# Late expert gate/up weight loads split into quarters on reused projection semaphores, and the order of two ScalarE steps in the attention loop

A Trainium2 kernel in raw Bass, reviewed for correctness before it was run.

## The reference

~~~python
import jax, jax.numpy as jnp
from jax import lax
import numpy as np
D_MODEL = 1024
BATCH = 1
SEQ = 512
DEPTH = 1
CHUNK = 64
Q_BLOCK = 128
EPS = 1e-6
GLA_HEADS = 4
GLA_DK = D_MODEL // 2 // GLA_HEADS
GLA_DV = D_MODEL // GLA_HEADS
GLA_GATE_RANK = 16
GLA_GATE_TEMP = 16.0
DSA_HEADS = 8
DSA_HEAD_DIM = 128
IDX_HEADS = 8
IDX_DIM = 64
TOPK_MAX = 256
N_GROUPS = 4
EXPERTS_PER_GROUP = 8
N_EXPERTS = N_GROUPS * EXPERTS_PER_GROUP
TOP_K_EXPERTS = 2
EXPERT_HIDDEN = D_MODEL // 2
GLA_QK_W = GLA_HEADS * GLA_DK
GLA_V_W = GLA_HEADS * GLA_DV
DSA_W = DSA_HEADS * DSA_HEAD_DIM
IN_SPLITS = (GLA_QK_W, GLA_QK_W, GLA_V_W, GLA_GATE_RANK, GLA_V_W,
             DSA_W, DSA_W, DSA_W, IDX_HEADS * IDX_DIM, IDX_DIM, IDX_HEADS,
             D_MODEL, D_MODEL)
IN_WIDTH = sum(IN_SPLITS)
kernel_name = "hybrid_gla_dsa_hiermoe_block"
def rms_norm(x, g):
    xf = x.astype(jnp.float32)
    y = xf * lax.rsqrt(jnp.mean(xf * xf, axis=-1, keepdims=True) + EPS)
    return y * g.astype(jnp.float32)
def layer_norm(x, g, b):
    xf = x.astype(jnp.float32)
    mu = jnp.mean(xf, axis=-1, keepdims=True)
    var = jnp.mean(jnp.square(xf - mu), axis=-1, keepdims=True)
    return (xf - mu) * lax.rsqrt(var + EPS) * g.astype(jnp.float32) + b.astype(jnp.float32)
def split_cols(z):
    offsets = [int(o) for o in np.cumsum(IN_SPLITS)[:-1]]
    return jnp.split(z, offsets, axis=-1)
def gla_branch(q, k, v, a_lr, r, w_a2, b_a, norm_g):
    B, S, _ = q.shape
    nc = S // CHUNK
    f32 = jnp.float32
    q = q.astype(f32).reshape(B, nc, CHUNK, GLA_HEADS, GLA_DK) * (GLA_DK ** -0.5)
    k = k.astype(f32).reshape(B, nc, CHUNK, GLA_HEADS, GLA_DK)
    v = v.astype(f32).reshape(B, nc, CHUNK, GLA_HEADS, GLA_DV)
    log_a = jax.nn.log_sigmoid((a_lr @ w_a2 + b_a).astype(f32)) / GLA_GATE_TEMP
    log_a = log_a.reshape(B, nc, CHUNK, GLA_HEADS, GLA_DK)
    cum = jnp.cumsum(log_a, axis=2)
    cum_end = cum[:, :, -1:]
    k_dec = k * jnp.exp(cum_end - cum)
    chunk_decay = jnp.exp(cum_end[:, :, 0])
    xs = (jnp.moveaxis(q, 1, 0), jnp.moveaxis(k_dec, 1, 0),
          jnp.moveaxis(v, 1, 0), jnp.moveaxis(chunk_decay, 1, 0))
    def step(state, inp):
        qc, kc, vc, dc = inp
        state = dc[..., None] * state + jnp.einsum('bchk,bchv->bhkv', kc, vc)
        out = jnp.einsum('bchk,bhkv->bchv', qc, state)
        return state, out
    s0 = jnp.zeros((B, GLA_HEADS, GLA_DK, GLA_DV), f32)
    _, o = lax.scan(step, s0, xs)
    o = jnp.moveaxis(o, 0, 1).reshape(B, S, GLA_HEADS, GLA_DV)
    o = rms_norm(o, norm_g)
    o = o * jax.nn.silu(r.astype(f32).reshape(B, S, GLA_HEADS, GLA_DV))
    return o.reshape(B, S, GLA_V_W)
def dsa_branch(q, k, v, qi, ki, wi, q_norm_g, k_norm_g, ln_g, ln_b):
    B, S, _ = q.shape
    f32 = jnp.float32
    topk = min(TOPK_MAX, S // 4)
    nb = S // Q_BLOCK
    q = rms_norm(q.reshape(B, S, DSA_HEADS, DSA_HEAD_DIM), q_norm_g)
    k = rms_norm(k.reshape(B, S, DSA_HEADS, DSA_HEAD_DIM), k_norm_g)
    v = v.astype(f32).reshape(B, S, DSA_HEADS, DSA_HEAD_DIM)
    qi = qi.astype(f32).reshape(B, S, IDX_HEADS, IDX_DIM)
    ki = layer_norm(ki, ln_g, ln_b)
    wi = wi.astype(f32) * (IDX_HEADS ** -0.5)
    key_chunk = jnp.arange(S) // CHUNK
    gather = jax.vmap(lambda arr, ids: arr[ids])
    def block(i):
        start = i * Q_BLOCK
        qb = lax.dynamic_slice_in_dim(q, start, Q_BLOCK, axis=1)
        qib = lax.dynamic_slice_in_dim(qi, start, Q_BLOCK, axis=1)
        wib = lax.dynamic_slice_in_dim(wi, start, Q_BLOCK, axis=1)
        q_chunk = (start + jnp.arange(Q_BLOCK)) // CHUNK
        admissible = key_chunk[None, :] <= q_chunk[:, None]
        idx_logits = jnp.einsum('bqhd,bsd->bqhs', qib, ki) * (IDX_DIM ** -0.5)
        score = jnp.einsum('bqh,bqhs->bqs', wib, jax.nn.relu(idx_logits))
        score = jnp.where(admissible[None], score, -jnp.inf)
        top_val, top_idx = lax.top_k(score, topk)
        valid = jnp.isfinite(top_val)
        k_sel = gather(k, top_idx)
        v_sel = gather(v, top_idx)
        logits = jnp.einsum('bqhd,bqkhd->bqhk', qb, k_sel) * (DSA_HEAD_DIM ** -0.5)
        logits = jnp.where(valid[:, :, None, :], logits, -jnp.inf)
        p = jax.nn.softmax(logits, axis=-1)
        return jnp.einsum('bqhk,bqkhd->bqhd', p, v_sel)
    o = lax.map(block, jnp.arange(nb))
    return jnp.moveaxis(o, 0, 1).reshape(B, S, DSA_W)
def hier_moe(h, w_rg, b_rg, w_re, b_re, w_gate, w_up, w_down):
    B, S, D = h.shape
    f32 = jnp.float32
    t = h.reshape(B * S, D)
    g_prob = jax.nn.softmax((t @ w_rg + b_rg).astype(f32), axis=-1)
    g_idx = jnp.argmax(g_prob, axis=-1)
    g_w = jnp.take_along_axis(g_prob, g_idx[:, None], axis=1)
    e_logits = (t @ w_re + b_re).astype(f32).reshape(B * S, N_GROUPS, EXPERTS_PER_GROUP)
    e_logits = jnp.take_along_axis(e_logits, g_idx[:, None, None], axis=1)[:, 0]
    e_prob = jax.nn.softmax(e_logits, axis=-1)
    top_p, top_e = lax.top_k(e_prob, TOP_K_EXPERTS)
    top_w = g_w * top_p / jnp.sum(top_p, axis=-1, keepdims=True)
    expert_ids = g_idx[:, None] * EXPERTS_PER_GROUP + top_e
    gates = jnp.einsum('tk,tke->te', top_w,
                       jax.nn.one_hot(expert_ids, N_EXPERTS, dtype=f32))
    y = jnp.zeros((B * S, D), f32)
    for e in range(N_EXPERTS):
        hid = jax.nn.silu(t @ w_gate[e]) * (t @ w_up[e])
        y = y + gates[:, e:e + 1] * (hid @ w_down[e]).astype(f32)
    return y.reshape(B, S, D)
def setup_inputs(seed: int = 0) -> dict:
    key = jax.random.key(seed)
    ks = jax.random.split(key, 24)
    f32 = jnp.float32
    L, D, F = DEPTH, D_MODEL, EXPERT_HIDDEN
    def nrm(k, shape, scale):
        return jax.random.normal(k, shape, f32) * scale
    return {
        "x": nrm(ks[0], (BATCH, SEQ, D), 1.0),
        "norm1_g": 1.0 + nrm(ks[1], (L, D), 0.05),
        "w_in": nrm(ks[2], (L, D, IN_WIDTH), D ** -0.5),
        "gla_w_a2": nrm(ks[3], (L, GLA_GATE_RANK, GLA_QK_W), GLA_GATE_RANK ** -0.5),
        "gla_b_a": nrm(ks[4], (L, GLA_QK_W), 0.02),
        "gla_norm_g": 1.0 + nrm(ks[5], (L, GLA_DV), 0.05),
        "dsa_q_norm_g": 1.0 + nrm(ks[6], (L, DSA_HEAD_DIM), 0.05),
        "dsa_k_norm_g": 1.0 + nrm(ks[7], (L, DSA_HEAD_DIM), 0.05),
        "idx_k_ln_g": 1.0 + nrm(ks[8], (L, IDX_DIM), 0.05),
        "idx_k_ln_b": nrm(ks[9], (L, IDX_DIM), 0.02),
        "w_branch_gla": nrm(ks[10], (L, GLA_V_W, D), GLA_V_W ** -0.5),
        "w_branch_dsa": nrm(ks[11], (L, DSA_W, D), DSA_W ** -0.5),
        "w_out": nrm(ks[12], (L, D, D), D ** -0.5),
        "norm2_g": 1.0 + nrm(ks[13], (L, D), 0.05),
        "w_router_group": nrm(ks[14], (L, D, N_GROUPS), D ** -0.5),
        "b_router_group": nrm(ks[15], (L, N_GROUPS), 0.01),
        "w_router_expert": nrm(ks[16], (L, D, N_EXPERTS), D ** -0.5),
        "b_router_expert": nrm(ks[17], (L, N_EXPERTS), 0.01),
        "w_exp_gate": nrm(ks[18], (L, N_EXPERTS, D, F), D ** -0.5),
        "w_exp_up": nrm(ks[19], (L, N_EXPERTS, D, F), D ** -0.5),
        "w_exp_down": nrm(ks[20], (L, N_EXPERTS, F, D), F ** -0.5),
    }
def reference(x, norm1_g, w_in, gla_w_a2, gla_b_a, gla_norm_g, dsa_q_norm_g, dsa_k_norm_g,
              idx_k_ln_g, idx_k_ln_b, w_branch_gla, w_branch_dsa, w_out, norm2_g,
              w_router_group, b_router_group, w_router_expert, b_router_expert,
              w_exp_gate, w_exp_up, w_exp_down):
    dt = x.dtype
    for l in range(DEPTH):
        h = rms_norm(x, norm1_g[l]).astype(dt)
        z = h @ w_in[l]
        (gq, gk, gv, ga, gr, dq, dk, dv, iq, ik, iw, gate_a, gate_b) = split_cols(z)
        o_gla = gla_branch(gq, gk, gv, ga, gr, gla_w_a2[l], gla_b_a[l], gla_norm_g[l]).astype(dt)
        o_dsa = dsa_branch(dq, dk, dv, iq, ik, iw, dsa_q_norm_g[l], dsa_k_norm_g[l],
                           idx_k_ln_g[l], idx_k_ln_b[l]).astype(dt)
        mix = (jax.nn.sigmoid(gate_a) * (o_gla @ w_branch_gla[l])
               + jax.nn.sigmoid(gate_b) * (o_dsa @ w_branch_dsa[l]))
        x = x + mix @ w_out[l]
        h2 = rms_norm(x, norm2_g[l]).astype(dt)
        x = x + hier_moe(h2, w_router_group[l], b_router_group[l], w_router_expert[l],
                         b_router_expert[l], w_exp_gate[l], w_exp_up[l], w_exp_down[l]).astype(dt)
    return x
_drawn_inputs = setup_inputs
def setup_inputs(seed=0):
    import zlib
    import numpy as np
    out = dict(_drawn_inputs(seed))
    spreads = {}
    factors = {'gla_b_a': 5.175,
     'dsa_q_norm_g': 3.841,
     'dsa_k_norm_g': 3.947,
     'idx_k_ln_b': 3.817,
     'b_router_group': 31.508,
     'b_router_expert': 5.509}
    for name, (base, spread) in spreads.items():
        noise = np.random.default_rng([zlib.crc32(name.encode()), seed]).standard_normal(out[name].shape)
        drawn = base * np.exp(spread * noise) if base else spread * noise
        out[name] = __import__('jax').numpy.asarray(drawn.astype(out[name].dtype))
    for name, factor in factors.items():
        out[name] = (out[name] * factor).astype(out[name].dtype)
    return out
~~~

## The kernel before

This version passed the check below.

Parts that the change does not touch are left out, as marked.

~~~python
from contextlib import ExitStack
import numpy as np
import concourse.bass as bass
from concourse import mybir
ALU = mybir.AluOpType
ACT = mybir.ActivationFunctionType
F32 = mybir.dt.float32
F32R = mybir.dt.float32r
BF16 = mybir.dt.bfloat16
I32 = mybir.dt.int32
U32 = mybir.dt.uint32
AX = mybir.AxisListType.X
P = 128
CHUNK = 64
EPS = 1e-6
GATE_TEMP = 16.0
TOPK_MAX = 256
TOP_E = 2
SLOTS = 48
WIDE = 64
NEG = -1.0e30
TAKEN = -3.0e38
PIECE = 4096
class Steps:
    def __init__(self, eng, sem, base=0):
        self.eng, self.sem, self.base, self.n = eng, sem, base, 0
    def did(self, instruction):
        instruction.then_inc(self.sem, 1)
        self.n += 1
        return self.n
    def settle(self, n=None):
        self.eng.wait_ge(self.sem, self.base + (self.n if n is None else n))
def encoder_block(nc, x, norm1_g, w_in, gla_w_a2, gla_b_a, gla_norm_g, dsa_q_norm_g, dsa_k_norm_g,
                  idx_k_ln_g, idx_k_ln_b, w_branch_gla, w_branch_dsa, w_out, norm2_g,
                  w_router_group, b_router_group, w_router_expert, b_router_expert,
                  w_exp_gate, w_exp_up, w_exp_down, out):
    _, S, D = x.shape
    RANK = gla_w_a2.shape[1]
    DK = D // 2 // 4
    DV = gla_norm_g.shape[1]
    GH = D // DV
    HD = dsa_q_norm_g.shape[1]
    H = D // HD
    ID = idx_k_ln_g.shape[1]
    G = w_router_group.shape[2]
    NE = w_router_expert.shape[2]
    EPG = NE // G
    F = w_exp_gate.shape[3]
    IH = (w_in.shape[2] - (2 * GH * DK + 2 * D + RANK + 3 * D + ID + 2 * D)) // (ID + 1)
    TOPK = min(TOPK_MAX, S // 4)
    T = S // P
    K = D // P
    NCH = S // CHUNK
    BLK = 512
    HALF = F // 2
# ... lines 56 to 58 left out
    O_GQ, O_GK, O_GV, O_GA, O_GR, O_DQ, O_DK, O_DV, O_IQ, O_IK, O_IW, O_SA, O_SB = offs[:13]
    assert O_DK == O_DQ + D and O_SB == O_SA + D
    PAIRS = S * TOP_E
    MORE = (PAIRS - 1) // SLOTS
    ROWS = MORE * SLOTS
    PAIRS_E = NE // 2
    MAX_TILES = (S - 1) // SLOTS + 1
# ... lines 66 to 71 left out
    x2_rows = nc.dram_tensor("x2_rows", (S, D), F32).ap()
    row_token = nc.dram_tensor("row_token", (ROWS, 2), I32).ap()
# ... lines 74 to 77 left out
    with ExitStack() as ctx:
        def sem(name):
            return ctx.enter_context(nc.semaphore(name))
        def sb(name, shape, dt=F32):
            return ctx.enter_context(nc.sbuf_tensor(name, shape, dt))
# ... lines 83 to 95 left out
        GATE_HI, GATE_LO, GATE_HI_AGAIN, GATE_ROWS = 0, 32, 64, 96
# ... lines 97 to 100 left out
        bank = [ctx.enter_context(nc.psum_tensor(f"bank{i}", [P, 512], F32)) for i in range(8)]
        def piece(i, n=1, words=None, off=0):
            return arena[:, i * PIECE + off:i * PIECE + off + (words or n * PIECE - off)]
        def piece_r(i, words=PIECE, off=0):
# ... lines 105 to 107 left out
        PAIR = PIECE // 2
# ... lines 109 to 122 left out
        AT, BT = [piece(i).rearrange("p (k t) -> p k t", k=K) for i in (9, 10)]
# ... lines 124 to 131 left out
        SMALL = ID + 32 + IH
# ... lines 133 to 160 left out
        R = len(ring)
# ... lines 162 to 250 left out
        names = """setup_done g1_loaded wsm_loaded small_loaded ms_ready xn_ready xT_ready hT_hi_ready hT_lo_ready
            wsm_hi_ready wsm_lo_ready whi_ready wlo_ready AT_hi_ready AT_lo_ready BT_hi_ready BT_lo_ready
            wout_loaded wout_hi_ready mix_hi_ready mix_lo_ready acc_ready small_ready ki_evicted small_evicted ki_norm_step
            kiT_ready wi_ps wi_ready idx_logit_ready relu_ready relu_used qk_sq_ready qk_sq_lo_ready qk_ms_ready
# ... lines 255 to 267 left out
        x_loaded = [sem(f"x_loaded{i}") for i in range(T)]
        w_loaded = [sem(f"w_loaded{i}") for i in range(8)]
        wgu_loaded = [sem(f"wgu_loaded{i}") for i in range(R)]
        wdn_loaded = [sem(f"wdn_loaded{i}") for i in range(3)]
        xg_loaded = [sem(f"xg_loaded{i}") for i in range(2)]
        B_IQ, B_GQ, B_GK, B_GV, B_GR, B_Q, B_DV, B_SA, B_END = 0, 1, 2, 3, 5, 7, 11, 13, 17
        TOKEN_BLOCKS = (B_GK, B_GV, B_GV + 1, B_GR, B_GR + 1, B_DV, B_DV + 1)
        N_IQ, N_GQ, N_GK, N_GV, N_GR, N_Q, N_DV, N_SA, N_END = [
            4 * b for b in (B_IQ, B_GQ, B_GK, B_GV, B_GR, B_Q, B_DV, B_SA, B_END)]
        Q_P = N_END
        Q_END = Q_P + 2 * K
# ... lines 279 to 287 left out
        def quarter(kind, q):
            at = pair_places(q // 2)[kind == w_hi]
            i, off = at // 2, at % 2 * PAIR
            return (piece(i, words=PAIR, off=off) if kind == w_raw else piece_r(i, PAIR, off)).rearrange(
                "p (k n) -> p k n", k=K)[:, :, q % 2 * P:(q % 2 + 1) * P]
        def four_quarters(kind, b):
            return piece_r(pair_places(2 * b)[kind == w_hi] // 2).rearrange("p (q k n) -> p q k n", q=2, k=K)
        def freed_by(q):
            return q // 4 * 4 + 4 if q // 4 in TOKEN_BLOCKS else q + 1
        def loaded_at(q):
            if q < Q_P:
                return q % 8, q // 8 + 1
            return 4 + q % 4, Q_P // 8 + (q - Q_P) // 4 + 1
        loads_behind, user = [], {}
        for q in range(Q_END):
            place = (pair_places(q // 2)[0], q % 2)
            loads_behind.append(freed_by(user[place]) if place in user else 0)
            user[place] = q
        split_behind = list(loads_behind)
        split_behind[N_DV:N_DV + 4] = [N_DV - 2, N_DV - 2, N_DV - 1, N_DV - 1]
        split_behind[N_SA:N_SA + 2] = [N_DV + 4, N_DV + 4]
        LATER = tuple(range(1, T))
        ADMITTED = slice(P, S)
        def split_through(n):
            upto = n
            while upto < min(n + 4, Q_END - 1) and split_behind[upto + 1] <= n:
                upto += 1
            return upto
        SETUP_EPS, SETUP_WSM, SETUP_IDENT, SETUP_ALL, SETUP_TOKENS = 1, 2, 3, 4, 5
        KI_MEAN, KI_CEN, KI_SQ, KI_VAR = 1, 2, 3, 4
        TILES = 2 * T
        COMB_BANKS = (2, 3, 6)
        COPIED = {3: 0, TILES - 1: 4}
        ADDED = [j for j in range(TILES) if j not in COPIED]
        def last_added(j):
            return TILES * (PAIRS_E - 1) + ADDED.index(j) + 1
        LOTS_FROM = 24
        LOTS = {R: 4, R + 1: 4, R + 2: 2, R + 3: 2, **{u: 2 for u in range(2 * LOTS_FROM, 2 * NE)}}
        def wgu_loads(u):
            return 16 * sum(LOTS.get(v, 1) for v in range(u % R, u + 1, R))
        def wdn_loads(e):
            return 16 * (e // 3 + 3)
        def combined_in(e):
            p, q = divmod(e, 2)
            if p == 0:
                return [], [], []
            tiles = list(range(TILES * (p - 1), TILES * p))
            if p == PAIRS_E - 1:
                return ([], tiles[6:], []) if q else (tiles[:3], tiles[3:4], tiles[4:6])
            tiles = tiles[T * q:T * q + T]
            first = 2 if q else 0
            return tiles[:first], tiles[first:first + 1], tiles[first + 1:]
        assert NE % 3 == 2 and NE % 2 == 0
        UNITS = H * T
        SMALL_DMAS = 9
        def first_rows_T(k):
            return bank[2 + k % 6][:, k // 6 * P:(k // 6 + 1) * P]
        def index_units(n):
            u = 4 * (n - N_GQ - 1)
            return range(max(u, 0), min(max(u + 4, 0), (T - 1) * IH))
        GATE_PASSES = 3 * 2 * K
        early = [2] + [1] * UNITS + [0]
        late = [1] + [1 if u % 5 in (1, 3) else 0 for u in range(1, UNITS + 2)]
        first_pass = [0]
        for u in range(UNITS + 2):
# ... lines 353 to 358 left out
        def _(sp):
            def load_quarter(q, src):
                sp.dma_start(quarter(w_raw, q), src).then_inc(w_loaded[loaded_at(q)[0]], 16)
            for t in LATER:
                sp.dma_start(x_sb[:, t, :], xd[:, t, :]).then_inc(x_loaded[t], 16)
            sp.dma_start(x_sb[:, 0, :], xd[:, 0, :]).then_inc(x_loaded[0], 16)
            load_quarter(0, wind[:, :, O_IQ:O_IQ + P])
            with nc.allow_non_contiguous_dma(reason="a few narrow columns, once"):
                sp.dma_start(g1c[:, :], norm1_g[0].rearrange("(k p) -> p k", p=P)).then_inc(s["g1_loaded"], 16)
            load_quarter(1, wind[:, :, O_IQ + P:O_IQ + 2 * P])
            sp.wait_ge(s["setup_done"], SETUP_WSM)
            with nc.allow_non_contiguous_dma(reason="a few narrow columns, once"):
# ... lines 371 to 373 left out
            for q in range(2, 4):
                load_quarter(q, wind[:, :, O_IQ + q * P:O_IQ + (q + 1) * P])
            small = s["small_loaded"]
            with nc.allow_non_contiguous_dma(reason="a few narrow columns, once"):
# ... lines 378 to 388 left out
            def load_next(q):
# ... lines 390 to 393 left out
                if q in (N_SA, N_SA + 1):
                    sp.wait_ge(s["oT_ready"], 2 * T)
                at = block_at[q // 4] + ((q + 2) % 4 if q // 4 == B_DV else q % 4) * P
                load_quarter(q, wind[:, :, at:at + P])
            for q in range(4, N_DV - 2):
                load_next(q)
# ... lines 400 to 403 left out
            for f in range(2):
                for i, src in enumerate((pad_, pbd_)):
                    sp.wait_ge(s["acc_ready"], freed_by(Q_P + 2 * f + i - 4))
                    load_quarter(Q_P + 2 * f + i, src[:, :, f * P:(f + 1) * P])
            sp.wait_ge(s["acc_ready"], N_END)
            for hf in range(2):
                sp.dma_start(wout_sb[hf], woutd[:, :, hf * BLK:(hf + 1) * BLK]).then_inc(s["wout_loaded"], 16)
            with sp.Fori(0, K // 2 - 1) as g:
                for j in range(2):
                    sp.wait_ge(s["f_ready"], g * 2 + (j + 1))
                    for i, src in enumerate((pad_, pbd_)):
                        load_quarter(Q_P + 2 * j + i, src[:, :, bass.ds(g * (2 * P) + (j + 2) * P, P)])
            def load_down(e):
                sp.dma_start(wdn[e % 3], wdd[e]).then_inc(wdn_loaded[e % 3], 16)
            def load_down_half(e, h, c=slice(0, 2)):
                sp.dma_start(wdn_half(e, h)[:, c, :], wdd[e][:, h, c, :]).then_inc(wdn_loaded[e % 3], 16)
            for e in range(2):
                load_down_half(e, 0)
                load_down_half(e + 3, 1)
            sp.wait_ge(s["f_ready"], K)
            def expert(dram, e):
                return dram[bass.ds(e, 1)].rearrange("e p k f -> p (e k) f")
            def expert_down(e):
                return wdd[bass.ds(e, 1)].rearrange("e p h c d -> p (e h) c d")
            sp.dma_start(x2, xd).then_inc(s["x_again"], 16)
            CHUNKS = slice(0, K), slice(0, K // 2), slice(K // 2, K)
            def load(u, ks=CHUNKS[0]):
                if u // 2 < 2:
                    src = wud_first if u % 2 else wgd_first
                else:
                    src = wud if u % 2 else wgd
                sp.dma_start(w_place[u % R][:, ks, :], src[u // 2][:, ks, :]).then_inc(wgu_loaded[u % R], 16)
            def load_both(e, ks, u):
                sp.dma_start(w_place[2 * e % R][:, ks, :], wgd[e][:, ks, :]).then_inc(wgu_loaded[u % R], 16)
                sp.dma_start(w_place[(2 * e + 1) % R][:, ks, :], wud[e][:, ks, :]).then_inc(wgu_loaded[u % R], 16)
            sp.wait_ge(s["mix_ready"], K)
            load(0)
            load(1)
            sp.wait_ge(wout_lo_ready[0], K)
            sp.wait_ge(s["low_mix_used"], 1)
            load(2)
            sp.wait_ge(s["x_out_ready"], T)
            load(3)
            sp.wait_ge(s["low_mix_used"], 2)
            load(4)
            sp.wait_ge(s["x_out_ready"], T + 2)
            load_down_half(2, 0)
            sp.wait_ge(s["x_out_ready"], T + 3)
            load_down_half(2, 1, slice(0, 1))
            sp.wait_ge(s["x_out_ready"], 2 * T)
            load(5)
            load_down_half(2, 1, slice(1, 2))
            load(6)
            sp.wait_ge(s["lg_ps"], T)
            load_down_half(1, 1)
            sp.wait_ge(s["xg_T"], 1)
            sp.wait_ge(s["idx_ps"], 1)
            load_down_half(0, 1)
            for i in range(3):
                sp.wait_ge(s["gu_part"], i + 1)
                load(R, slice(2 * i, 2 * i + 2))
                load(R + 1, slice(2 * i, 2 * i + 2))
            sp.wait_ge(s["gu_ready"], 1)
            load(R, slice(6, K))
            load(R + 1, slice(6, K))
            sp.wait_ge(s["gu_part"], 4)
            load(R + 2, CHUNKS[1])
            load(R + 3, CHUNKS[1])
            sp.wait_ge(s["gu_ready"], 2)
            load(R + 2, CHUNKS[2])
            load(R + 3, CHUNKS[2])
            for e in range(4, NE - 1):
                if e > 4:
                    sp.wait_ge(s["gu_ready"], e - 2)
                    if e < LOTS_FROM:
                        load(2 * e + 1)
                    if e + 1 < LOTS_FROM:
                        load(2 * e + 2)
                    if e >= LOTS_FROM:
                        load_both(e, CHUNKS[1], 2 * e)
                        load_both(e, CHUNKS[2], 2 * e + 1)
                if e == 4:
                    sp.wait_ge(s["y_ready"], 1)
                    load_down_half(3, 0)
                if e < NE - 2:
                    sp.wait_ge(s["y_ready"], e - 2)
                    if e == 4:
                        load_down_half(4, 0)
                    else:
                        load_down(e)
            sp.wait_ge(s["gu_ready"], NE - 3)
            load_both(NE - 1, CHUNKS[1], 2 * NE - 2)
            load_both(NE - 1, CHUNKS[2], 2 * NE - 1)
            for e in (NE - 2, NE - 1):
                sp.wait_ge(s["y_ready"], e - 2)
                load_down(e)
            sp.wait_ge(s["own_ready"], 1)
            n_more = sp.value_load(own_i[0:1, MORE:MORE + 1], min_val=0, max_val=MORE)
            with sp.If(n_more > 0):
                sp.wait_ge(s["y_ready"], NE)
                with sp.Fori(0, n_more) as t:
                    e = sp.value_load(own_i[0:1, bass.ds(t, 1)], min_val=0, max_val=NE - 1)
                    sp.wait_ge(s["y_ready"], t + NE)
                    sp.dma_start(w_place[0], expert(wgd, e)).then_inc(s["m_w"], 16)
                    sp.dma_start(w_place[1], expert(wud, e)).then_inc(s["m_w"], 16)
                    sp.dma_start(wdn[0], expert_down(e))\
                        .then_inc(s["m_w"], 16)
            for j in ADDED:
                hf, t = divmod(j, T)
                sp.wait_ge(s["x_added"], last_added(j))
                sp.dma_start(outd[:, t, hf * BLK:(hf + 1) * BLK], x2[:, t, hf * BLK:(hf + 1) * BLK])\
                    .then_inc(s["out_stored"], 16)
            sp.wait_ge(s["out_stored"], 16 * TILES)
        @block.tensor
        def _(pe):
# ... lines 519 to 522 left out
            def feature_pass(n, i):
# ... lines 524 to 526 left out
                if i == 2:
                    pe.wait_ge(s["wlo_ready"], n + 1)
                w, h = quarter(w_lo if i == 2 else w_hi, n), hT_lo if i == 1 else hT_hi
                cols = ADMITTED if n < N_GQ else slice(0, S)
                for k in range(K):
                    last = mm(bank[n % 2][:, cols], w[:, k, :], h[:, k, cols],
# ... lines 533 to 538 left out
            def token_tile(n):
# ... lines 540 to 543 left out
                for h, w in ((hT_hi, hi), (hT_lo, hi), (hT_hi, lo)):
                    if w is lo:
                        pe.wait_ge(s["wlo_ready"], 4 * b + 4)
                    for k in range(K):
                        last = mm(bank[n % 2][:, :], h[:, k, t * P:(t + 1) * P], w[:, :, k, :],
                                  start=(w is hi and h is hT_hi and k == 0), stop=(w is lo and k == K - 1))
                last.then_inc(s["acc_ready"], 1)
            pe.wait_ge(s["setup_done"], SETUP_IDENT)
# ... lines 552 to 558 left out
            def first_tile(w, h, k):
                return mm(bank[0][:, ADMITTED], quarter(w, 0)[:, k, :], h[:, k, ADMITTED],
                          start=(w is w_hi and h is hT_hi and k == 0), stop=(w is w_lo and k == K - 1))
            for k in range(K):
                pe.wait_ge(s["hT_hi_ready"], k + 1)
# ... lines 564 to 583 left out
            for w, h in ((wsm_hi, hT_hi), (wsm_lo, hT_hi), (wsm_hi, hT_lo)):
                for k in range(K):
                    last = mm(bank[6][0:SMALL, :], w[:, k, :], h[:, k, :],
                              start=(w is wsm_hi and h is hT_hi and k == 0), stop=(h is hT_lo and k == K - 1))
            last.then_inc(s["small_ready"], 1)
            for c in range(2, 4):
# ... lines 590 to 813 left out
            HIGH, LOW_MIX, LOW_W = 0, 1, 2
            PASSES = (HIGH, LOW_MIX, LOW_W), (LOW_MIX, LOW_W, HIGH)
            def out_pass(n, i, ks):
                hf, t = divmod(n, T)
                m, w = ((mix_hi, wout_hi[hf]), (mix_lo, wout_hi[hf]), (mix_hi, wout_lo[hf]))[i]
# ... lines 819 to 821 left out
                if i == LOW_MIX and n == 0:
                    pe.wait_ge(s["mix_lo_ready"], K)
                for k in ks:
                    if t == 0 and first:
                        pe.wait_ge(s["wout_hi_ready"], K * hf + k + 1)
# ... lines 827 to 846 left out
            for t in range(T):
# ... lines 848 to 855 left out
                if t >= 2:
                    ranks(t - 2)
            def first_rows(t, ks=range(K)):
                if t < T - 1:
                    pe.wait_ge(s["sel_ready"], t + 1)
                else:
                    pe.wait_ge(s["last_sel_ready"], 1)
                if t == 0:
                    pe.wait_ge(s["x2_ready"], 2 * T if K - 1 in ks else T + 1)
                for k in ks:
                    last = mm(bank[4 + k // 4 * 3][:, k % 4 * P:(k % 4 + 1) * P], x2[:, t, k * P:(k + 1) * P],
                              first_sel[:, t].rearrange("p q r -> p (q r)"),
# ... lines 868 to 882 left out
                          start=(j == 0), stop=(j == T - 1))
            last.then_inc(s["counts_ready"], 1)
            first_rows(T - 1)
            pe.wait_ge(s["placed"], T)
            for t in range(T):
                tokens_of_slots(t)
            def slot_scales():
                pe.wait_ge(s["rsg_ready"], 1)
                for t in range(T):
                    for k in range(TOP_E):
                        for half in range(2):
                            last = mm(bank[2][half * WIDE:(half + 1) * WIDE, 0:2 * NE], in_slot[:, t, k, :],
                                      rsg[:, k, t].rearrange("p v e -> p (v e)"),
                                      start=(t == 0 and k == 0), stop=(t == T - 1 and k == TOP_E - 1))
                last.then_inc(s["slot_sc_ps"], 1)
            def gather_transposes(b, done, ks=range(K)):
                for k in ks:
                    last = tr(bank[4 + k // 4 * 3][:, k % 4 * P:(k % 4 + 1) * P],
                              xg[b].rearrange("p (q k) -> p k q", k=K)[:, k, :], ident[:, :])
                if K - 1 in ks:
                    last.then_inc(done, 1)
            def gate_up(onto, both, q, done, parts=(), second_lot=None):
                for k in range(K):
                    if k in parts:
                        last.then_inc(s["gu_part"], 1)
                    if k == K // 2 and second_lot is not None:
                        pe.wait_ge(*second_lot)
                    for hf in range(2):
                        last = mm(onto[hf * WIDE:(hf + 1) * WIDE, :], hTe[q][:, k, :],
                                  both[:, :, k, hf * HALF:(hf + 1) * HALF], start=(k == 0), stop=(k == K - 1))
                last.then_inc(done, 1)
            def hidden_transposes(done):
                for c in range(2):
                    last = tr(bank[5][:, c * P:(c + 1) * P], hid.rearrange("p (q c) -> p c q", c=2)[:, c, :], ident[:, :])
                last.then_inc(done, 1)
            def down(onto, halves, q, done):
                for k in range(F // P):
                    for hf in range(2):
                        half = (hf + q) % 2
                        last = mm(onto[half * WIDE:(half + 1) * WIDE, :], hidT[:, k % 2, k // 2, :],
                                  halves[k // 2][:, k % 2, hf * 512:(hf + 1) * 512], start=(k == 0), stop=(k == F // P - 1))
                last.then_inc(done, 1)
            def combine_tile(onto, picked, hi, lo, t, done):
                mm(onto, picked[:, t * P:(t + 1) * P], hi, start=True, stop=False)
                mm(onto, picked[:, t * P:(t + 1) * P], lo, start=False, stop=True).then_inc(done, 1)
            def combine(tiles):
                for c in tiles:
                    p, j = divmod(c, TILES)
                    hf, t = divmod(j, T)
                    if t == 0:
                        pe.wait_ge(s["pick_ready"], 2 * p + hf + 1)
                        pe.wait_ge(s["y_lo_ready"], 4 * p + 4 if hf else 4 * p + 3)
                    if c >= 3:
                        pe.wait_ge(s["x_added"], c - 2)
                    combine_tile(bank[COMB_BANKS[c % 3]][:, :], pick[hf], y_hi[p % 2][hf], y_lo[p % 2][hf], t, s["comb_ps"])
            def combine_last():
# ... lines 939 to 942 left out
                    mm(bank[b][:, :], ident[:, :], x2[:, t, hf * BLK:(hf + 1) * BLK], start=True, stop=False)
                for j in range(TILES):
                    hf, t = divmod(j, T)
                    if t == 0:
                        pe.wait_ge(s["pick_ready"], 2 * p + hf + 1)
                        pe.wait_ge(s["y_lo_ready"], 4 * p + 4 if hf else 4 * p + 3)
                    b = COPIED[j] if j in COPIED else COMB_BANKS[ADDED.index(j) % 3]
                    if j not in COPIED and ADDED.index(j) >= 3:
                        pe.wait_ge(s["x_added"], last_added(ADDED[ADDED.index(j) - 3]))
                    cols = slice(t * P, (t + 1) * P)
                    mm(bank[b][:, :], pick[hf][:, cols], y_hi[p % 2][hf], start=j not in COPIED, stop=False)
                    mm(bank[b][:, :], pick[hf][:, cols], y_lo[p % 2][hf], start=False, stop=True)\
                        .then_inc(s["comb_ps"], 1)
            def product(e):
                gate, up = 2 * e, 2 * e + 1
                up_loaded = wgu_loaded[up % R], wgu_loads(up)
                pe.wait_ge(wgu_loaded[gate % R], wgu_loads(gate))
                if e < LOTS_FROM:
                    pe.wait_ge(*up_loaded)
                pe.wait_ge(s["he_ready"], e + 1)
                gate_up(product_bank(e), both_of(e)[0], e % 2, s["gu_ready"], {0: (2, 4, 6), 1: (4,)}.get(e, ()),
                        up_loaded if e >= LOTS_FROM else None)
            def next_rows(p, ks=range(K)):
                pe.wait_ge(s["he_ready"], 2 * p)
                pe.wait_ge(xg_loaded[p % 2], 16 * ((p + 1) // 2))
                gather_transposes(p % 2, s["xg_T"], ks)
            def transposes_of(e):
                pe.wait_ge(s["hid_ready"], e + 1)
                hidden_transposes(s["hidT_ps"])
            def down_of(e):
                pe.wait_ge(s["hidT_ready"], e + 1)
                pe.wait_ge(wdn_loaded[e % 3], wdn_loads(e))
                if e >= 1 and y_bank(e) is bank[1]:
                    pe.wait_ge(s["y_lo_ready"], 2 * e)
                down(y_bank(e), [wdn_half(e, h) for h in range(2)], e % 2, s["y_ready"])
            product(0)
            slot_scales()
            product(1)
            for e in range(2):
                transposes_of(e)
                next_rows(1, range(e * K // 2, (e + 1) * K // 2))
                down_of(e)
            for e in range(2, NE):
# ... lines 986 to 998 left out
            with pe.If(n_more > 0):
                pe.wait_ge(s["x_added"], TILES * (PAIRS_E - 1))
                pe.wait_ge(s["y_lo_ready"], 2 * NE)
                with pe.Fori(0, n_more) as t:
# ... lines 1003 to 1005 left out
                    pe.wait_ge(s["he_ready"], t + (NE + 1))
                    gate_up(bank[0], both_of(0)[0], 0, s["gu_ready"])
                    pe.wait_ge(s["hid_ready"], t + (NE + 1))
                    hidden_transposes(s["hidT_ps"])
# ... lines 1010 to 1021 left out
        def _(act):
            A = nc.scalar.activation
# ... lines 1024 to 1032 left out
            for i, t in enumerate((*LATER, 0)):
                square_rows(i, t)
                root_rows(i, t)
            done = [1]
            def split_hi(upto):
                while done[0] <= min(upto, Q_END - 1):
                    q = done[0]
                    act.wait_ge(w_loaded[loaded_at(q)[0]], 16 * loaded_at(q)[1])
                    if q == N_DV:
                        act.wait_ge(s["kv_ready"], 2 * T)
                    A(quarter(w_hi, q), quarter(w_raw, q), ACT.Copy).then_inc(s["whi_ready"], 1)
                    done[0] += 1
            def before_tile(n):
                split_hi(split_through(n))
# ... lines 1047 to 1119 left out
            def evict_out(t, hf):
                act.wait_ge(s["oT_ready"], 2 * t + hf + 1)
                A(AT[:, 4 * hf:4 * hf + 4, t * P:(t + 1) * P],
                  bank[7][:, :].rearrange("p (k t) -> p k t", k=4), ACT.Copy).then_inc(s["AT_ready"], 1)
            for j in range(2 * H):
# ... lines 1125 to 1154 left out
            def gate_tile(n):
                before_tile(N_SA + n)
                act.wait_ge(s["acc_ready"], N_SA + n + 1)
                A(gates[n // K][:, n % K], by_token_tile(bank[n % 2][:, :]), ACT.Exp, scale=-1.0)\
                    .then_inc(acc_free[n % 2], 1)
            def hi_of(dst, src, k, done_):
                A(dst[:, k], src[:, k], ACT.Copy).then_inc(s[done_], 1)
            act.wait_ge(s["AT_ready"], 2 * T)
            for u in range(UNITS + 2):
                if u < UNITS:
                    n = (u % T + 1) * P
                    act.wait_ge(s["lmax_ready"], u + 1)
                    A(prob[u % 3][:, 0:n], prob[u % 3][:, 0:n], ACT.Exp, bias=nmx[:, u:u + 1],
                      scale=float(HD) ** -0.5, accum_out=psm[:, u:u + 1]).then_inc(s["prob_ready"], 1)
                if u >= 2:
                    v = u - 2
                    n = (v % T + 1) * P
                    act.wait_ge(s["pT_ready"], v + 1)
                    if v >= 3:
                        act.wait_ge(s["av_done"], v - 2)
                    A(probT[v % 3][:, 0:n], bank[4 + v % 2][:, 0:n], ACT.Copy).then_inc(s["pT_evicted"], 1)
                    if v % T == 0 and v >= T:
                        act.wait_ge(s["av_done"], v)
                        h = v // T - 1
                        A(BT[:, h, :], bank[6 + h % 2][:, :], ACT.Copy).then_inc(s["BT_ready"], 1)
                for n in gate_tiles(u):
                    gate_tile(n)
                if u >= T and u % T == 0:
                    hi_of(AT_hi, AT, u // T - 1, "AT_hi_ready")
                if u > T and u % T == 2 and u // T - 1 < H - 1:
                    act.wait_ge(s["BT_ready"], u // T)
                    hi_of(BT_hi, BT, u // T - 1, "BT_hi_ready")
            act.wait_ge(s["av_done"], UNITS)
            A(BT[:, H - 1, :], bank[6 + (H - 1) % 2][:, :], ACT.Copy).then_inc(s["BT_ready"], 1)
            act.wait_ge(s["BT_ready"], H)
            hi_of(BT_hi, BT, H - 1, "BT_hi_ready")
            split_hi(Q_P + 3)
            for f in range(K):
                split_hi(Q_P + 2 * f + 5)
                if f >= 1:
                    act.wait_ge(s["mix_ready"], f)
                    hi_of(mix_hi, mixT, f - 1, "mix_hi_ready")
            act.wait_ge(s["AT_used"], 1)
            for hf in range(2):
                act.wait_ge(s["wout_loaded"], 16 * (hf + 1))
                for k in range(K):
                    hi_of(wout_hi[hf], wout_sb[hf], k, "wout_hi_ready")
                if hf == 0:
                    act.wait_ge(s["f_ready"], K)
                    act.wait_ge(s["mix_ready"], K)
                    hi_of(mix_hi, mixT, K - 1, "mix_hi_ready")
            rows = x2_rows.rearrange("(t p) d -> p t d", p=P)
            def mean_square_of_x2(t, hf):
# ... lines 1208 to 1210 left out
                A(squares, x2[:, t, hf * BLK:(hf + 1) * BLK], ACT.Square, scale=float(D) ** -0.5,
                  accum_out=(ms if hf else ms_first)[:, t:t + 1]).then_inc(s["h2_ms"], 1)
            def root_of_x2(t):
                act.wait_ge(s["h2_ms"], T + t + 2)
# ... lines 1215 to 1234 left out
            A(wt[:, 1, :], wt[:, 1, :], ACT.Exp).then_inc(s["exps_out"], 1)
            def high_parts(onto, b, q, done):
                for hf in range(2):
                    half = (hf + q) % 2
                    rows = slice(half * WIDE, (half + 1) * WIDE)
                    A(y_hi[b][hf][rows, :], onto[rows, :], ACT.Copy).then_inc(done, 1)
            act.wait_ge(s["slot_sc_ready"], 1)
            def silu(e):
                act.wait_ge(s["gu_ready"], e + 1)
                A(silu_g, gate_half(e), ACT.Silu, scale=slot_sc[:, 0, e:e + 1]).then_inc(s["silu_ready"], 1)
            for e in range(NE):
                p, q = divmod(e, 2)
                if e not in (1, NE - 1):
                    silu(e)
                act.wait_ge(s["hidT_ps"], e + 1)
# ... lines 1250 to 1283 left out
        def _(dve):
            V = nc.vector
# ... lines 1286 to 1289 left out
            def norm_rows(i, t):
                dve.wait_ge(s["rs_ready"], i + 1)
                st.did(V.reciprocal(rs[:, t:t + 1], ms[:, t:t + 1]))
                st.settle()
                V.tensor_scalar(xn[:, t, :], x_sb[:, t, :], rs[:, t:t + 1], None, ALU.mult).then_inc(s["xn_ready"], 1)
            def lo_of_rows(n, k, cols, picture):
                dve.wait_ge(s["hT_hi_ready"], n + k + 1)
# ... lines 1297 to 1316 left out
            V.tensor_scalar(wiT[0:IH, :], bank[6][ID + 32:ID + 32 + IH, :], float(ID) ** -0.5 * float(IH) ** -0.5,
                            None, ALU.mult).then_inc(s["small_evicted"], 1)
            dve.wait_ge(s["ki_evicted"], 1)
            dve.wait_ge(s["ki_norm_step"], KI_MEAN)
# ... lines 1321 to 1352 left out
            ROUNDS = TOPK // 8
# ... lines 1354 to 1533 left out
            def place(t):
# ... lines 1535 to 1557 left out
                last.then_inc(s["placed"], 1)
            def evict_gathered(q, done, g2=g2w):
                for c in range(2):
                    last = V.tensor_tensor(hTe[q][:, 4 * c:4 * c + 4, :],
                                           bank[4 + 3 * c][:, :].rearrange("p (k s) -> p k s", k=4)[
                                               :, :, q * WIDE:(q + 1) * WIDE],
                                           g2[:, 4 * c:4 * c + 4].unsqueeze(2).to_broadcast([P, 4, WIDE]), ALU.mult)
                last.then_inc(done, 1)
            st.did(V.memset(lg[:, :, :], NEG))
            for n in range(T):
# ... lines 1568 to 1665 left out
            def pick_tokens(p):
                for hf in range(2):
                    V.tensor_scalar(pick[hf], tok_iota, tok_pair[:, hf, p:p + 1], None, ALU.is_equal)\
                        .then_inc(s["pick_ready"], 1)
            def low_part(onto, b, q, hf, done):
                half = (hf + q) % 2
                rows = slice(half * WIDE, (half + 1) * WIDE)
                V.tensor_tensor(y_lo[b][hf][rows, :], onto[rows, :], y_hi[b][hf][rows, :].bitcast(F32), ALU.subtract)\
                    .then_inc(done, 1)
            def gated(e):
                dve.wait_ge(s["silu_ready"], e + 1)
# ... lines 1677 to 1746 left out
        def _(pool):
            Q = nc.gpsimd
# ... lines 1749 to 1778 left out
            def split_lo(first, end):
                for q in range(first, end):
                    pool.wait_ge(s["whi_ready"], q + 1)
                    Q.tensor_tensor(quarter(w_lo, q), quarter(w_raw, q), quarter(w_hi, q).bitcast(F32),
                                    ALU.subtract).then_inc(s["wlo_ready"], 1)
            pool.wait_ge(w_loaded[0], 16)
            Q.tensor_copy(quarter(w_hi, 0), quarter(w_raw, 0)).then_inc(s["whi_ready"], 1)
            split_lo(0, 1)
# ... lines 1787 to 1859 left out
            pool.wait_ge(s["table_zero"], 16)
            def scatter(entries, k, t, end, done):
                pool.indirect_dma_start(
                    out=row_token, out_offset=bass.IndirectOffsetOnAxis(ap=entries[:, k, t:t + 1], axis=0),
                    in_=entry[:, k, t, :], in_offset=None, bounds_check=end - 1, oob_is_err=False)\
                    .then_inc(done, 16)
            def spread(columns, choice, t):
                return Q.tensor_tensor(columns[:, t], in_slot[:, t, choice, :].unsqueeze(1).to_broadcast([P, 2, WIDE]),
# ... lines 1868 to 1876 left out
            pool.wait_ge(s["x2_stored"], 16 * (T + 1))
            def gather(sl, tokens, done):
                pool.indirect_dma_start(
                    out=xg[sl], out_offset=None, in_=x2_rows,
                    in_offset=bass.IndirectOffsetOnAxis(ap=tokens, axis=0),
                    bounds_check=S - 1, oob_is_err=False).then_inc(done, 16)
            pool.wait_ge(s["lg_ps"], T)
            for p in range(1, PAIRS_E):
# ... lines 1885 to 1909 left out
_NAMES = ['x', 'norm1_g', 'w_in', 'gla_w_a2', 'gla_b_a', 'gla_norm_g', 'dsa_q_norm_g', 'dsa_k_norm_g',
# ... lines 1911 to 1913 left out
def kernel(**inputs):
# ... lines 1915 to 1918 left out
    for name in _NAMES:
        a = np.ascontiguousarray(inputs[name])
        arrays[name + "_in"] = a
        args.append(nc.dram_tensor(name + "_in", a.shape, mybir.dt.from_np(a.dtype), kind="ExternalInput").ap())
    shape = arrays["x_in"].shape
    args.append(nc.dram_tensor("out_rows", shape, F32, kind="ExternalOutput").ap())
# ... lines 1925 to 1928 left out
~~~

## The change

For experts from `LOTS_FROM` on, the gate and up weights arrive in four quarters of two K-chunks each instead of two halves, so the product can begin after a quarter and wait only for the chunks it is about to read. Quarters one and three keep the `wgu_loaded` semaphores. Quarters two and four reuse `w_loaded` semaphores left over from the projections, counted on from their final projection values. On ScalarE the high part of `AT` is made before the gate tiles of the same step, so TensorE can have it sooner.

~~~diff
--- before.py
+++ after.py
@@ -324,8 +324,14 @@
         LOTS_FROM = 24
         LOTS = {R: 4, R + 1: 4, R + 2: 2, R + 3: 2, **{u: 2 for u in range(2 * LOTS_FROM, 2 * NE)}}
         def wgu_loads(u):
             return 16 * sum(LOTS.get(v, 1) for v in range(u % R, u + 1, R))
+        def second_quarter_loaded(e):
+            return w_loaded[e % 3]
+        def fourth_quarter_loaded(e):
+            return w_loaded[4 + e % 3]
+        def quarter_loads(e, projections):
+            return 16 * projections + 32 * ((e - LOTS_FROM) // 3 + 1)
         def wdn_loads(e):
             return 16 * (e // 3 + 3)
         def combined_in(e):
             p, q = divmod(e, 2)
@@ -432,11 +438,17 @@
                     src = wud_first if u % 2 else wgd_first
                 else:
                     src = wud if u % 2 else wgd
                 sp.dma_start(w_place[u % R][:, ks, :], src[u // 2][:, ks, :]).then_inc(wgu_loaded[u % R], 16)
-            def load_both(e, ks, u):
-                sp.dma_start(w_place[2 * e % R][:, ks, :], wgd[e][:, ks, :]).then_inc(wgu_loaded[u % R], 16)
-                sp.dma_start(w_place[(2 * e + 1) % R][:, ks, :], wud[e][:, ks, :]).then_inc(wgu_loaded[u % R], 16)
+            def load_quarter(e, i, landed):
+                ks = slice(2 * i, 2 * i + 2)
+                sp.dma_start(w_place[2 * e % R][:, ks, :], wgd[e][:, ks, :]).then_inc(landed, 16)
+                sp.dma_start(w_place[(2 * e + 1) % R][:, ks, :], wud[e][:, ks, :]).then_inc(landed, 16)
+            def load_quarters(e):
+                load_quarter(e, 0, wgu_loaded[2 * e % R])
+                load_quarter(e, 1, second_quarter_loaded(e))
+                load_quarter(e, 2, wgu_loaded[(2 * e + 1) % R])
+                load_quarter(e, 3, fourth_quarter_loaded(e))
             sp.wait_ge(s["mix_ready"], K)
             load(0)
             load(1)
             sp.wait_ge(wout_lo_ready[0], K)
@@ -479,10 +491,9 @@
                         load(2 * e + 1)
                     if e + 1 < LOTS_FROM:
                         load(2 * e + 2)
                     if e >= LOTS_FROM:
-                        load_both(e, CHUNKS[1], 2 * e)
-                        load_both(e, CHUNKS[2], 2 * e + 1)
+                        load_quarters(e)
                 if e == 4:
                     sp.wait_ge(s["y_ready"], 1)
                     load_down_half(3, 0)
                 if e < NE - 2:
@@ -491,10 +502,9 @@
                         load_down_half(4, 0)
                     else:
                         load_down(e)
             sp.wait_ge(s["gu_ready"], NE - 3)
-            load_both(NE - 1, CHUNKS[1], 2 * NE - 2)
-            load_both(NE - 1, CHUNKS[2], 2 * NE - 1)
+            load_quarters(NE - 1)
             for e in (NE - 2, NE - 1):
                 sp.wait_ge(s["y_ready"], e - 2)
                 load_down(e)
             sp.wait_ge(s["own_ready"], 1)
@@ -900,14 +910,14 @@
                     last = tr(bank[4 + k // 4 * 3][:, k % 4 * P:(k % 4 + 1) * P],
                               xg[b].rearrange("p (q k) -> p k q", k=K)[:, k, :], ident[:, :])
                 if K - 1 in ks:
                     last.then_inc(done, 1)
-            def gate_up(onto, both, q, done, parts=(), second_lot=None):
+            def gate_up(onto, both, q, done, parts=(), quarters=None):
                 for k in range(K):
                     if k in parts:
                         last.then_inc(s["gu_part"], 1)
-                    if k == K // 2 and second_lot is not None:
-                        pe.wait_ge(*second_lot)
+                    if quarters is not None and k in (2, 4, 6):
+                        pe.wait_ge(*quarters[k // 2 - 1])
                     for hf in range(2):
                         last = mm(onto[hf * WIDE:(hf + 1) * WIDE, :], hTe[q][:, k, :],
                                   both[:, :, k, hf * HALF:(hf + 1) * HALF], start=(k == 0), stop=(k == K - 1))
                 last.then_inc(done, 1)
@@ -960,9 +970,10 @@
                 if e < LOTS_FROM:
                     pe.wait_ge(*up_loaded)
                 pe.wait_ge(s["he_ready"], e + 1)
                 gate_up(product_bank(e), both_of(e)[0], e % 2, s["gu_ready"], {0: (2, 4, 6), 1: (4,)}.get(e, ()),
-                        up_loaded if e >= LOTS_FROM else None)
+                        ((second_quarter_loaded(e), quarter_loads(e, Q_P // 8)), up_loaded,
+                         (fourth_quarter_loaded(e), quarter_loads(e, Q_P // 8 + (Q_END - Q_P) // 4))) if e >= LOTS_FROM else None)
             def next_rows(p, ks=range(K)):
                 pe.wait_ge(s["he_ready"], 2 * p)
                 pe.wait_ge(xg_loaded[p % 2], 16 * ((p + 1) // 2))
                 gather_transposes(p % 2, s["xg_T"], ks)
@@ -1176,12 +1187,12 @@
                     if v % T == 0 and v >= T:
                         act.wait_ge(s["av_done"], v)
                         h = v // T - 1
                         A(BT[:, h, :], bank[6 + h % 2][:, :], ACT.Copy).then_inc(s["BT_ready"], 1)
+                if u >= T and u % T == 0:
+                    hi_of(AT_hi, AT, u // T - 1, "AT_hi_ready")
                 for n in gate_tiles(u):
                     gate_tile(n)
-                if u >= T and u % T == 0:
-                    hi_of(AT_hi, AT, u // T - 1, "AT_hi_ready")
                 if u > T and u % T == 2 and u // T - 1 < H - 1:
                     act.wait_ge(s["BT_ready"], u // T)
                     hi_of(BT_hi, BT, u // T - 1, "BT_hi_ready")
             act.wait_ge(s["av_done"], UNITS)
~~~

## The check

The check is the build for the chip, then a run in the instruction-level simulator with its race detector on. The run must end, and the outputs must be finite and agree with the reference within bounds. The ways it can end:

A. it passes
B. a data race: two accesses to the same memory (SBUF, PSUM or DRAM) that nothing orders, a PSUM bank conflict among them
C. a semaphore race: a wait that different increments can meet, or an increment or clear that is not ordered with a wait and can change what the wait sees
D. deadlock or hang: instructions wait on each other for ever, whether the build finds the cycle, the simulator stops, or the run times out
E. NaN or inf turns up in an output or on the way
F. wrong values: finite, but they differ from the reference by more than the check allows
G. a read of memory that was never written or still holds another tile's data, or an access out of bounds
H. the build refuses the kernel: no space, an operand or instruction that the hardware rules do not allow, or a check of the builder such as low-precision accumulation
I. the chip stops the program with an error

## The review, before the run

Sizes: K=8, T=4 and NE=32. `B_END` is 17, so `N_END = Q_P = 68` and `Q_END = 84`. Loads 0 to 6 precede `load(R)`, so R=7.

**Name reuse.** `load_quarter` is defined twice in the sync block. The first form's visible calls (the projection quarters and the `Fori` over `f_ready`) are traced before the second definition rebinds the name. `load_quarters` calls the new one. Safe.

**Ring places.** Expert e loads into the places of units 2e-7 and 2e-6, which belong to experts e-4 and e-3. `sp.wait_ge(s["gu_ready"], e - 2)` covers both, and the last expert waits for `NE - 3`. Safe.

**Quarters one and three.** Each puts two DMAs, +32, on `wgu_loaded[2e % R]` and `wgu_loaded[(2e+1) % R]`. `LOTS` still gives 2 for every u ≥ 48, so `wgu_loads` matches. `quarters[k // 2 - 1]` maps k=2, 4, 6 to the second, third and fourth quarter. Safe.

**Quarter four.** It uses `w_loaded[4 + e % 3]`. Projection quarters q<68 with q%8 in 4..7 number 8 per semaphore. The 16 quarters from `Q_P` on add 4 each, through `4 + q % 4`. The base is therefore 12 loads, 192. The wait passes `Q_P // 8 + (Q_END - Q_P) // 4` = 12, so e=24 waits for 192+32=224, both DMAs. Safe.

**Quarter two.** It uses `w_loaded[e % 3]`, that is semaphores 0, 1 and 2. By `return q % 8, q // 8 + 1`, semaphore 0 takes q=0, 8, …, 64, which is nine loads. Semaphores 1 and 2 likewise take nine, ending at q=65 and 66. ScalarE's `split_hi` confirms it: for q=64 it waits for `w_loaded[0]` ≥ 16·9 = 144. The base is 144, but the new wait passes `Q_P // 8` = 8, which is 128.

- e=24: before its loads the semaphore holds 144. The gate DMA brings 160 and the up DMA 176. TensorE waits for 128 + 32 = 160.
- e=27: the semaphore goes 176, 192, 208; the wait is 192.
- e=30: it goes 208, 224, 240; the wait is 224.
- Semaphores 1 and 2 are short by the same 16 for e=25, 28, 31 and e=26, 29.

So the wait at k=2 covers one DMA of the pair. The matmuls at k=2 and 3 read `both[:, :, k, ...]`, gate and up together. The up DMA into `w_place[(2 * e + 1) % R][:, 2:4, :]` has no semaphore edge to them. Earlier waits cover only quarter one, and `up_loaded` at k=4 comes after these reads. The Trainium skill's DMA page says that only the full increment shows that data has landed, and that DMAs sharing an engine are not ordered by it.

**Which report comes first.** The wait at 160 could also be called a wait that either DMA can meet. However, the version before already has two back-to-back sync-queue DMAs on `wout_loaded`, with ScalarE waiting for `16 * (hf + 1)`, and it passed. An intermediate wait on one queue's DMAs therefore seems to be accepted as ordered. What remains is the up-quarter write against the matmul read, an unordered SBUF access. Without the detector, stale weights could give wrong values.

**Hang.** Every new wait is at or below the final count, and the loads of expert e are issued behind waits for earlier experts, so none can block for ever.

**ScalarE reorder.** `hi_of(AT_hi, AT, ...)` reads `AT`, covered by `act.wait_ge(s["AT_ready"], 2 * T)`. It adds no wait and only raises `AT_hi_ready` sooner. The placement of `AT_hi` in the arena is not shown, so an ordering formerly lent by the gate tile's `acc_ready` wait cannot be fully excluded. It is a lesser risk.

**Shapes and numerics.** Two-chunk slices of the same views are already used for `load(R, slice(2 * i, 2 * i + 2))`. The accumulation order and the start/stop flags are unchanged.

Least trusted place: `quarter_loads(e, Q_P // 8)` for `second_quarter_loaded`.

Chances: A 4%, B 74%, C 15%, D 1%, E 1%, F 3%, G 1%, H 1%, I 0%.

Forecast: B.

## The result

The version failed with a semaphore race.

~~~text
SemaphoreRace: PE (I-5186) waits for semaphore $233 w_loaded0 >= 160, which can be met by SP (I-400) (incremented it to 160) and also by SP (I-401) (incremented it to 176): on hardware the wait may pass after either.
~~~

## The repair

A later version passed the same check. Against the failing version:

~~~diff
--- before.py
+++ after.py
@@ -965,19 +965,19 @@
                         .then_inc(s["comb_ps"], 1)
             def product(e):
                 gate, up = 2 * e, 2 * e + 1
                 up_loaded = wgu_loaded[up % R], wgu_loads(up)
                 pe.wait_ge(wgu_loaded[gate % R], wgu_loads(gate))
                 if e < LOTS_FROM:
                     pe.wait_ge(*up_loaded)
                 pe.wait_ge(s["he_ready"], e + 1)
                 gate_up(product_bank(e), both_of(e)[0], e % 2, s["gu_ready"], {0: (2, 4, 6), 1: (4,)}.get(e, ()),
-                        ((second_quarter_loaded(e), quarter_loads(e, Q_P // 8)), up_loaded,
+                        ((second_quarter_loaded(e), quarter_loads(e, (Q_P + 4) // 8)), up_loaded,
                          (fourth_quarter_loaded(e), quarter_loads(e, Q_P // 8 + (Q_END - Q_P) // 4))) if e >= LOTS_FROM else None)
             def next_rows(p, ks=range(K)):
                 pe.wait_ge(s["he_ready"], 2 * p)
                 pe.wait_ge(xg_loaded[p % 2], 16 * ((p + 1) // 2))
                 gather_transposes(p % 2, s["xg_T"], ks)
             def transposes_of(e):
                 pe.wait_ge(s["hid_ready"], e + 1)
                 hidden_transposes(s["hidT_ps"])
             def down_of(e):
~~~

## Why

**The fault.** The second-quarter wait in `product` starts from a count that is one load too low. It is `quarter_loads(e, Q_P // 8)` on `second_quarter_loaded(e)`, which returns `w_loaded[e % 3]`.

`N_END = Q_P = 68`, so `Q_P // 8` is 8. By `return q % 8, q // 8 + 1`, the 68 projection quarters are dealt over eight semaphores. 68 is 8·8 + 4, so semaphores 0 to 3 each take a ninth load. Semaphore 0 takes q = 0, 8, …, 64. Its base is therefore 9·16 = 144, not 128.

For e=24, `quarter_loads` gives 16·8 + 32·1 = 160. `load_quarter(e, 1, second_quarter_loaded(e))` issues two DMAs on that semaphore. The gate DMA takes it from 144 to 160 and the up DMA from 160 to 176. These are the numbers in the message: `w_loaded0 >= 160`, met by I-400 "(incremented it to 160)" and also by I-401 "(incremented it to 176)". The consecutive SP numbers fit the two `dma_start` lines of that one call.

The wait asks for one completion where two DMAs are in flight. It names neither DMA, although the matmuls at k=2 and 3 read both tensors through `both[:, :, k, ...]`. The same shortfall of 16 follows by count for every e from 24 to 31, on semaphores 0, 1 and 2. The tool reported only the one wait.

**The repair.** The only changed line passes `(Q_P + 4) // 8`, which is 72 // 8 = 9. For e=24 the wait becomes 144 + 32 = 176, and that value needs both DMAs. For e=27 it is 208 and for e=30 it is 240, each the full count at that point.

Later loads cannot meet the wait early. The loads of e=27 on semaphore 0 wait for `gu_ready` at 25, which comes only when product 24 is finished. Those of e=30 wait for 28. So the repair cures the missing order and does not merely silence the check.

**Lines with no part in it.** The fourth-quarter base, 8 + 16 // 4 = 12 loads, was right, because semaphores 4 to 7 take eight projection loads and four from `Q_P` on. The quarters on `wgu_loaded`, the second definition of `load_quarter` and the ScalarE move of `hi_of(AT_hi, ...)` are untouched by the repair, and the repaired version passed.

**Not settled.** No run shows whether the detector would also have reported the up-quarter write against the matmul read. Nor does any run show whether the simulated values were wrong. It is also not shown why the two back-to-back DMAs on `wout_loaded`, awaited one by one, pass the check.

## On a chip

It could do harm on a chip: TensorE could pass the wait after 16 of the 32 increments and multiply gate or up chunks 2 and 3 that still hold, in part or in whole, the place's earlier weights, giving wrong values with no error. How often the loads would be that late is not shown. This rests on the kernel's counts and on the Trainium skill's DMA page, which says that a wait can pass early when two DMAs in flight share one semaphore; no chip run is shown.

## The review in hindsight

The review found the cause exactly: the base of 144 against 128, the wait at 160, and gate and up DMAs reaching 160 and 176. It then chose B and left C at 15%.

The step that went wrong is "An intermediate wait on one queue's DMAs therefore seems to be accepted as ordered." It generalised from the single `wout_loaded` case in a version that passed. Why that case passes was not established, so it could not carry a rule about the detector.

The review had already written that the wait "could also be called a wait that either DMA can meet", which is what C describes. The page it cited points the same way, since completions of two DMAs sharing a semaphore can fill each other's count. The unordered read of the up quarter is a consequence of that wait, and the tool reported the wait itself.

## What to carry to other kernels

When a semaphore is reused for a later phase, derive its base by counting the earlier increments on each index; a floor division is one short for the indices that take the remainder. Compare the result with a wait elsewhere that already states the final count, as ScalarE's 16·9 for q=64 did here. When several DMAs in flight share a semaphore, a value below the sum of all of them does not tell which one has landed; check also that no later DMA on that semaphore can meet the wait early.
